# A change to a kernel

A Trainium2 kernel in raw Bass. Each change is traced through the code before it is run; then its result is given, and at the end why.

## The inputs

From the reference program:

~~~python
D_MODEL = 1024
BATCH = 1
SEQ = 256
DEPTH = 2
D_MIX = D_MODEL
MLSTM_HEADS = 4
MLSTM_DQK = D_MODEL // 8
MLSTM_DV = D_MODEL // 8
MLSTM_WIDTH = MLSTM_HEADS * MLSTM_DV
CONV_WIDTH = D_MIX - MLSTM_WIDTH
CONV_K = 3
CHUNK = 64
N_GROUPS = 4
EXPERTS_PER_GROUP = 4
TOP_K = 2
D_EXPERT = D_MODEL // 2
ALPHA = (2 * DEPTH) ** 0.25
BETA = (8 * DEPTH) ** -0.25
LN_EPS = 1e-5
IN_SIZES = (MLSTM_HEADS * MLSTM_DQK, MLSTM_HEADS * MLSTM_DQK, MLSTM_WIDTH, MLSTM_WIDTH,
            MLSTM_HEADS, MLSTM_HEADS, CONV_WIDTH, CONV_WIDTH, CONV_WIDTH)
D_IN = sum(IN_SIZES)
kernel_name = 'hybrid_mlstm_shortconv_hiermoe_deepnorm_adaln'
_drawn_inputs = setup_inputs
def setup_inputs(seed: int = 0) -> dict:
    key = jax.random.key(seed)
    ks = jax.random.split(key, 24)
    nrm = jax.random.normal
    H = MLSTM_HEADS
    G, E, F = N_GROUPS, EXPERTS_PER_GROUP, D_EXPERT
    x = nrm(ks[0], (BATCH, SEQ, D_MODEL), jnp.float32)
    c = nrm(ks[1], (BATCH, D_MODEL), jnp.float32)
    w_ada = nrm(ks[2], (DEPTH, D_MODEL, 6 * D_MODEL)) * (0.2 * D_MODEL ** -0.5)
    b_ada = 0.02 * nrm(ks[3], (DEPTH, 6 * D_MODEL))
    w_in = nrm(ks[4], (DEPTH, D_MODEL, D_IN)) * D_MODEL ** -0.5
    b_i = 0.1 * nrm(ks[5], (DEPTH, H))
    b_f = jnp.linspace(3.0, 6.0, H)[None, :] + 0.1 * nrm(ks[6], (DEPTH, H))
    b_gates = jnp.concatenate([b_i, b_f], axis=-1)
    mh_norm_w = 1.0 + 0.02 * nrm(ks[7], (DEPTH, MLSTM_WIDTH))
    w_conv = nrm(ks[8], (DEPTH, CONV_K, CONV_WIDTH)) * CONV_K ** -0.5
    w_out = nrm(ks[9], (DEPTH, D_MIX, D_MODEL)) * (BETA * D_MIX ** -0.5)
    ln1_g = 1.0 + 0.02 * nrm(ks[10], (DEPTH, D_MODEL))
    ln1_b = 0.02 * nrm(ks[11], (DEPTH, D_MODEL))
    w_grp = nrm(ks[12], (DEPTH, D_MODEL, G)) * D_MODEL ** -0.5
    b_grp = 0.01 * nrm(ks[13], (DEPTH, G))
    w_router = nrm(ks[14], (DEPTH, D_MODEL, G * E)) * D_MODEL ** -0.5
    b_router = 0.01 * nrm(ks[15], (DEPTH, G * E))
    w_gate = nrm(ks[16], (DEPTH, G, E, D_MODEL, F)) * D_MODEL ** -0.5
    w_up = nrm(ks[17], (DEPTH, G, E, D_MODEL, F)) * D_MODEL ** -0.5
    w_down = nrm(ks[18], (DEPTH, G, E, F, D_MODEL)) * (BETA * F ** -0.5)
    ln2_g = 1.0 + 0.02 * nrm(ks[19], (DEPTH, D_MODEL))
    ln2_b = 0.02 * nrm(ks[20], (DEPTH, D_MODEL))
    return {'x': x, 'c': c, 'w_ada': w_ada, 'b_ada': b_ada, 'w_in': w_in, 'b_gates': b_gates,
            'mh_norm_w': mh_norm_w, 'w_conv': w_conv, 'w_out': w_out, 'ln1_g': ln1_g,
            'ln1_b': ln1_b, 'w_grp': w_grp, 'b_grp': b_grp, 'w_router': w_router,
            'b_router': b_router, 'w_gate': w_gate, 'w_up': w_up, 'w_down': w_down,
            'ln2_g': ln2_g, 'ln2_b': ln2_b}
def setup_inputs(seed=0):
    import zlib
    import numpy as np
    out = dict(_drawn_inputs(seed))
    spreads = {}
    factors = {'mh_norm_w': 8.0, 'b_grp': 23.018, 'b_router': 20.486}
    for name, (base, spread) in spreads.items():
        noise = np.random.default_rng([zlib.crc32(name.encode()), seed]).standard_normal(out[name].shape)
        drawn = base * np.exp(spread * noise) if base else spread * noise
        out[name] = jnp.asarray(drawn.astype(out[name].dtype))
    for name, factor in factors.items():
        out[name] = (out[name] * factor).astype(out[name].dtype)
    return out
~~~

## The kernel

This version passes the check below. Parts that the changes do not touch are left out, as marked.

~~~python
from collections import deque
from contextlib import ExitStack
import concourse.bass as bass
from concourse import mybir
ACT = mybir.ActivationFunctionType
ALU = mybir.AluOpType
AX = mybir.AxisListType
F32 = mybir.dt.float32
BF16 = mybir.dt.bfloat16
I32 = mybir.dt.int32
P = 128
HEADS = 4
# ... lines 13 to 15 left out
def trunk_kernel(nc, x, c, w_ada, b_ada, w_in, b_gates, mh_norm_w, w_conv, w_out, ln1_g, ln1_b,
                 w_grp, b_grp, w_router, b_router, w_gate, w_up, w_down, ln2_g, ln2_b, out):
    _, SEQ, D = x.shape
    DEPTH = w_in.shape[0]
    G, E, _, F = w_gate.shape[1:]
    T = SEQ // P
    KC = D // P
# ... lines 23 to 26 left out
    EXPERTS = G * E
    PAIRS = EXPERTS // 2
# ... lines 29 to 34 left out
    COLS = 512
    STREAM = [[("ada", 0, i) for i in range(4)], []]
    STREAM[0] += [("proj", 0, 0), ("proj", 0, 1), ("ada", 1, 0), ("ada", 0, 4), ("ada", 0, 5), ("proj", 0, 2), ("ada", 0, 6),
                  ("ada", 0, 7), ("proj", 0, 3), ("ada", 0, 8), ("ada", 0, 9), ("proj", 0, 4), ("ada", 1, 1), ("proj", 0, 5),
                  ("proj", 0, 6), ("ada", 1, 2), ("ada", 0, 10), ("ada", 0, 11), ("wout", 0, 0), ("ada", 1, 3), ("wout", 0, 1)]
    STREAM[1] += [("proj", 1, 0), ("proj", 1, 1), ("ada", 1, 4), ("ada", 1, 5), ("proj", 1, 2), ("ada", 1, 6), ("ada", 1, 7),
                  ("proj", 1, 3), ("ada", 1, 8), ("ada", 1, 9), ("proj", 1, 4), ("proj", 1, 5), ("proj", 1, 6), ("ada", 1, 10),
# ... lines 42 to 67 left out
    with ctx:
# ... lines 69 to 72 left out
        bank = [ctx.enter_context(nc.psum_tensor(f"bank{i}", [P, COLS], F32)) for i in range(8)]
# ... lines 74 to 77 left out
        w_route_sb = sb("w_route_sb", [P, DEPTH, KC, G + EXPERTS])
        ident = sb("ident", [P, P])
        causal = sb("causal", [P, 3 * P])
        before = sb("before", [P, P], BF16)
# ... lines 82 to 84 left out
        ones = sb("ones", [P, P])
        partials = sb("partials", [P, P])
        fold = sb("fold", [P, G + EXPERTS])
# ... lines 88 to 92 left out
        zeros = sb("zeros", [P, COLS], BF16)
        b_gates_col = sb("b_gates_col", [8, DEPTH])
        b_route_row = sb("b_route_row", [P, DEPTH, G + EXPERTS])
# ... lines 96 to 108 left out
        part = bench[:, GATE2 - 4:KC, :]
        X = sb("X", [P, T, D])
# ... lines 111 to 145 left out
        logit = sb("logit", [P, T, G + EXPERTS])
# ... lines 147 to 155 left out
        tick = sb("tick", [P, 1])
        dif = sb("dif", [P, T, G + 1])
        dexp = sb("dexp", [P, T, G + 1])
        wsum = sb("wsum", [P, T, 3])
        comb = sb("comb", [P, T, EXPERTS])
        mask = sb("mask", [P, T, EXPERTS], BF16)
        pos = sb("pos", [P, T, EXPERTS])
        pmax = sb("pmax", [P, 1])
        pall = sb("pall", [1, 1])
        flag = sb("flag", [1, DEPTH], I32)
        disp = [ccT[:, i, :].rearrange("p (t s) -> p t s", t=T) for i in range(2)]
        dispw = [ccT[:, 2 + i, :].rearrange("p (t s) -> p t s", t=T) for i in range(2)]
        xg = [buf.rearrange("p h s -> p (h s)").rearrange("p (k s) -> p k s", k=KC)
# ... lines 169 to 175 stand in the diff
        sent = [hb[:, 1, i * SEQ:i * SEQ + P].bitcast(BF16) for i in range(2)]
        dn_parts = [expo[:, :, :].rearrange("p h s -> p (h s)")[:, i * COLS:(i + 1) * COLS].bitcast(BF16) for i in range(3)]
        landed = [sem(f"landed{i}") for i in range(RING + 1)]
        x_landed, x_late, first_rows = sem("x_landed"), sem("x_late"), sem("first_rows")
        c_landed = sem("c_landed")
        cols_landed = sem("cols_landed")
        small_landed = [sem(f"small_landed{l}") for l in range(DEPTH)]
        route_landed = sem("route_landed")
        rows_landed, head_landed = sem("rows_landed"), sem("head_landed")
        gate_landed = sem("gate_landed")
        consts = sem("consts")
        const_step = sem("const_step")
        dve_consts = sem("dve_consts")
        weighed, early_weighed = sem("weighed"), sem("early_weighed")
        cT_ready, cond_ready, cols_ready, cols_copied = sem("cT_ready"), sem("cond_ready"), sem("cols_ready"), sem("cols_copied")
        ada_sum, ada_part, in_ext, early_ext = sem("ada_sum"), sem("ada_part"), sem("in_ext"), sem("early_ext")
        moe_sum, moe_copied, moe_ext, row_ext = sem("moe_sum"), sem("moe_copied"), sem("moe_ext"), sem("row_ext")
        early_sum, early_copied = sem("early_sum"), sem("early_copied")
        mod_in_ready, mod_moe_ready, gate_row_ready = sem("mod_in_ready"), sem("mod_moe_ready"), sem("gate_row_ready")
# ... lines 195 to 203 left out
        logT_done, logT_copied, logit_done = sem("logT_done"), sem("logT_copied"), sem("logit_done")
# ... lines 205 to 210 left out
        cleared, seeded, y_block = sem("cleared"), sem("seeded"), sem("y_block")
        dve_step, act_step = sem("dve_step"), sem("act_step")
        stored = sem("stored")
        class ExpertSems:
            def __init__(self, tag):
# ... lines 216 to 222 left out
                self.sg = sem(f"silu_ready{tag}")
# ... lines 224 to 232 left out
        main = ExpertSems("")
# ... lines 234 to 238 left out
        def unit_source(unit):
            kind, l, i = unit
            w, col = {"ada": (w_ada, ADA_COL), "proj": (w_in, PROJ_COL), "wout": (w_out, [0, COLS])}[kind]
            return w[l].rearrange("(k p) n -> p k n", p=P)[:, :, col[i]:col[i] + COLS]
        def slot(unit):
            return SLOT[PLACE[unit]]
        def arrived(eng, kind, l, i):
            n = PLACE[kind, l, i]
            eng.wait_ge(landed[SLOT[n]], 16 * (USE[n] + 1))
        def expert_slots(l, p):
            return [SLOT[MOE[l] + 6 * p + j] for j in range(6)]
        def expert_arrived(eng, l, j, p):
            n = MOE[l] + 6 * p + j
            eng.wait_ge(landed[SLOT[n]], 16 * (USE[n] + 1))
        def weighed_sums(l, i):
            if i < 4:
# ... lines 255 to 261 stand in the diff
            return 8 * l + i - 3
        def blocks_before(u):
            return [4, 8, 10, 12, 16, 20, 24][u]
        def released(eng, n):
            if n not in UNIT_AT:
                l = DEPTH - 1 if n >= MOE[-1] else 0
                pair, j = divmod(n - MOE[l], 6)
                expert_released(eng, PAIRS * l + pair, j)
                return
            kind, l, i = UNIT_AT[n]
            if kind == "proj":
                eng.wait_ge(proj_done, NBLK * l + blocks_before(i))
            elif kind == "wout":
                eng.wait_ge(mix_done, 5 * l + (2, 5)[i])
# ... lines 276 to 281 left out
        def expert_released(eng, n, j):
            if j < 4:
                eng.wait_ge((main.gate, main.up)[j // 2], 2 * n + j % 2 + 1)
            else:
                eng.wait_ge(main.down, 3 * n + 2 * (j % 2) + 1)
        def expert_dma(eng, l, p, j, s, signal):
            rows = 4 if j < 4 else 2
            first = (l * EXPERTS + 2 * p) * (rows // 2)
# ... lines 290 to 307 left out
        def _(sp):
# ... lines 309 to 318 left out
            for l in range(DEPTH):
                for unit in STREAM[l]:
# ... lines 321 to 323 left out
                    if unit == ("proj", 0, 0):
                        for t in range(T):
                            sp.dma_start(X[:, t, :], x[0, t * P:(t + 1) * P, :]).then_inc((x_landed, x_late)[t], 16)
# ... lines 327 to 343 left out
                with sp.If(more != 0):
                    sp.wait_ge(main.down, 3 * PAIRS * (l + 1))
# ... lines 346 to 352 left out
            sp.dma_start(out[0, 0:P, :], X[:, 0, :]).then_inc(stored, 16)
            for cols, done in in_halves:
                sp.wait_ge(done, DEPTH + 1 if done is half_ready else 2 * T * DEPTH)
                sp.dma_start(out[0, P:SEQ, cols], X[:, 1, cols]).then_inc(stored, 16)
            sp.wait_ge(stored, 16 * 3)
        @block.gpsimd
        def _(pool):
# ... lines 360 to 371 left out
            def load_route(i):
                pool.dma_start(b_route_row[:, i, 0:G], b_grp[i].partition_broadcast(P)).then_inc(route_landed, 16)
                pool.dma_start(b_route_row[:, i, G:G + EXPERTS], b_router[i].partition_broadcast(P)).then_inc(route_landed, 16)
                for c in range(0, KC, 2):
                    o = rows_of(c).start
                    for w, n0, n1 in ((w_grp, 0, G), (w_router, G, G + EXPERTS)):
# ... lines 378 to 385 left out
            pool.memset(ones[:, :], 1.0).then_inc(const_step, 1)
# ... lines 387 to 411 left out
            for r in range(4):
                pool.wait_ge(const_step, 24 + r)
                select(fold[:, :], [[-1, G + EXPERTS]], -32 * r, 1, ALU.not_equal, 1.0).then_inc(const_step, 1)
            for l in range(DEPTH):
                if l:
                    pool.wait_ge(x_full, l)
                arrived(pool, "proj", l, 4 if l == 0 else 1)
                load_gate_row(l, 0)
                load_head_weight(l)
                if l == 0:
                    arrived(pool, "wout", l, 1)
                load_norm_rows(l, 0)
                if l == 0:
                    for i in range(DEPTH):
                        load_route(i)
                    for i in range(1, DEPTH):
                        load_gates(pool, i)
# ... lines 429 to 434 stand in the diff
            def stay_busy(n, bk=7):
                for _ in range(n):
                    pe.matmul(bank[bk][:, :], zeros[:, 0:P], zeros[:, :], start=True, stop=True)
            def ada_unit(i):
                if i >= 2:
                    pe.wait_ge(ada_part, i - 1)
                if i == 3:
                    pe.wait_ge(first_rows, 16)
                else:
                    arrived(pe, "ada", 0, i)
                w = ring[slot(("ada", 0, i))]
                for kc in range(KC):
                    g = kc % 4
                    if i == 3 and kc == 4:
                        arrived(pe, "ada", 0, i)
# ... lines 450 to 452 left out
            def columns(bk, i, rows, sums, done):
                for q in range(4):
# ... lines 455 to 458 left out
                    last = pe.matmul(bank[bk][:, to:to + 1], sums[:, cols], rows[:, 0:1], start=True, stop=True)
                last.then_inc(done, 1)
            def gate_row_half(l, i):
                pe.wait_ge(weighed, turn(l, i))
                pe.matmul(bank[4 + i % 2][:, :], ones[:, :], weighed_sums(l, i), start=True, stop=True).then_inc(row_ext, 1)
            def four_sums(bk, l, units, done):
                for g, i in enumerate(units):
                    last = pe.matmul(bank[bk][32 * g:32 * g + 32, :], ones[:, 0:32], weighed_sums(l, i),
                                     start=True, stop=True, tile_position=(0, 32 * g))
                last.then_inc(done, 1)
            def four_columns(bk, sums, pieces, done):
                for q, cols in enumerate(pieces):
                    last = pe.transpose(bank[bk][:, q * P:(q + 1) * P], sums[:, cols], ident[:, :])
                last.then_inc(done, 1)
# ... lines 473 to 482 left out
            def ada_units():
                for i in range(4):
# ... lines 485 to 487 left out
                    if i < 3:
                        stay_busy(3, 3)
# ... lines 490 to 492 left out
                    columns(6, i, partials, part[:, i % 2, :], in_ext)
                    if i < 3:
                        stay_busy(6, 3)
# ... lines 496 to 501 left out
            def transpose_half(t, ready, cols, order):
                for i, kc in enumerate(order):
                    if i % 4 == 0:
                        pe.wait_ge(*ready[i // 4])
                    last = pe.transpose(bank[2 * t + i // 4][:, (i % 4) * P:(i % 4 + 1) * P], X[:, t, cols(kc)], ident[:, :])
                    if i % 4 == 3:
                        last.then_inc(xT_ready, 1)
            def clear_quarters(bk):
                pe.matmul(bank[bk][:, 0:SEQ], zeros[:, 0:P], zeros[:, 0:SEQ], start=True, stop=False, skip_group_check=True)
            def in_quarters(bk, weights, done, tokens=slice(0, SEQ)):
                n = weights.shape[2]
                for kc in range(KC):
                    g = kc % 4
                    last = pe.matmul(bank[bk][32 * g:32 * g + n, tokens], weights[:, kc, :], uT[:, kc, tokens], start=False,
                                     stop=(kc >= 4), tile_position=(0, 32 * g), skip_group_check=True)
                last.then_inc(done, 1)
            def route_quarters(t):
                for i, kc in enumerate(by_half):
                    g = i % 4
                    last = pe.matmul(bank[6 - t][32 * g:32 * g + G + EXPERTS, 0:P], route_fold[:, kc, 0, :], uT[:, i, t * P:(t + 1) * P],
                                     start=False, stop=(i >= 4), tile_position=(0, 32 * g), skip_group_check=True)
                last.then_inc(logT_done, 1)
            def proj_block(l, u, b0, q):
                w = ring[slot(("proj", l, u))]
# ... lines 526 to 530 left out
            def proj_channels(l, u, b0):
                arrived(pe, "proj", l, u)
                for q in range(4):
                    proj_block(l, u, b0, q)
            def proj_tokens(l, u, b0):
                arrived(pe, "proj", l, u)
                w = ring[slot(("proj", l, u))]
                for t in range(T):
                    wait_block(l, b0 + t)
                    for kc in range(KC):
                        last = pe.matmul(bank[4 + (b0 + t) % 4][:, :], uT[:, kc, t * P:(t + 1) * P],
                                         w[:, kc, :], start=(kc == 0), stop=(kc == KC - 1))
                    last.then_inc(proj_done, 1)
            def gather(S, n, b):
                pe.wait_ge(S.disp, n + 1)
                if S is main and n % PAIRS:
                    pe.wait_ge(S.dn_left, n - 1)
# ... lines 548 to 554 stand in the diff
                                         start=(t == 0), stop=(t == T - 1))
                    if kc % 4 == 3:
                        last.then_inc(S.gath, 1)
            def gate_up(bk, b, s, here, done):
                for h in range(2):
                    here(h)
                    for k in range(4):
                        for j in range(2):
                            last = pe.matmul(bank[bk][CAP * j:CAP * (j + 1), :], xg[b][:, 4 * h + k, CAP * j:CAP * (j + 1)],
                                             ring[s[h]][:, 4 * j + k, :], start=(h == 0 and k == 0),
                                             stop=(h == 1 and k == 3), tile_position=(0, CAP * j))
                    last.then_inc(done, 1)
            def hidden_T(S, n):
                pe.wait_ge(S.hh, n + 1)
# ... lines 569 to 594 left out
            def combine(S, n, b, half, last_pair=False):
                if half == 0:
                    pe.wait_ge(S.cTc, n + 1)
                if S is main and not last_pair:
                    pe.wait_ge(dn_parted, 2 * (n - n // PAIRS) + half + 1)
                    for t in range(T):
                        for i in range(3):
                            last = pe.matmul(bank[2 * t + half][:, :], sent[b][:, t * P:(t + 1) * P],
                                             dn_parts[i][:, half * COLS:(half + 1) * COLS], start=False, stop=False,
                                             skip_group_check=True)
# ... lines 605 to 608 left out
                for t in range(T):
                    last = pe.matmul(bank[2 * t + half][:, :], combT[b][:, t * P:(t + 1) * P],
                                     dn[:, half * COLS:(half + 1) * COLS], start=False, stop=False,
                                     skip_group_check=True)
                    if last_pair:
                        last.then_inc(y_block, 1)
                if half and not last_pair:
                    last.then_inc(S.added, 1)
            def pair(l, p):
                n, b = PAIRS * l + p, p % 2
                s = expert_slots(l, p)
                def here(i):
                    pe.wait_ge((main.xg_act, main.xg_dve)[i], n + 1)
                    expert_arrived(pe, l, i, p)
                gate_up(4, b, s[0:2], here, main.gate)
                if p == 0:
                    pe.wait_ge(pmax_ready, l + 1)
                    pe.transpose(bank[5][0:1, 0:P], pmax[:, :], ident[:, :]).then_inc(pmaxT_done, 1)
                if p + 1 < PAIRS:
                    gather(main, n + 1, 1 - b)
# ... lines 629 to 634 stand in the diff
                    combine(main, n - 1, 1 - b, 0)
                if p + 1 < PAIRS:
                    pe.wait_ge(main.xg_act, n + 2)
                    pe.wait_ge(main.xg_dve, n + 2)
                else:
                    pe.wait_ge(main.dn_right, n)
                combine_T(main, n, b)
# ... lines 642 to 647 stand in the diff
            pe.wait_ge(consts, 1)
            pe.wait_ge(c_landed, 16)
            pe.transpose(bank[6][:, 256:256 + KC], c_rows, ident[0:KC, 0:KC]).then_inc(cT_ready, 1)
            pe.wait_ge(cond_ready, 1)
            stay_busy(10, 3)
            for l in range(DEPTH):
                straight = lambda kc: slice(kc * P, (kc + 1) * P)
                if l == 0:
                    ada_units()
                    transpose_half(1, [(x_late, 16)] * 2, straight, range(KC))
                else:
                    stay_busy(4, 5)
                    for t in range(T):
                        transpose_half(t, [(x_ready, 2 * T * l - T + t + 1), (hat_act, T * (l - 1) + t + 1)], straight, range(KC))
                stay_busy(4, 5)
# ... lines 663 to 667 left out
                arrived(pe, "proj", l, 0)
# ... lines 669 to 714 left out
                four_columns(3, moe_sums, even_odd, moe_ext)
# ... lines 716 to 724 left out
                for half in range(2):
                    arrived(pe, "wout", l, half)
                    w = ring[slot(("wout", l, half))]
                    for t in range(T):
                        if t and half:
                            pe.wait_ge(mod_moe_ready, 2 * l + 1)
                        for to, cols in out_pieces(t, half):
                            for kc in range(KC):
                                last = pe.matmul(to, mixT[:, kc, t * P:(t + 1) * P], w[:, kc, cols],
                                                 start=(kc == 0), stop=(kc == KC - 1))
                            last.then_inc(mix_done, 1)
                transpose_half(0, [(x_ready, 2 * T * l + 1)] * 2, rows_of, by_half)
                transpose_half(1, [(y_ready, 2 * l + 1), (y_ready, 2 * l + 2)], rows_of, by_half)
                for t in range(T):
                    pe.matmul(bank[6 - t][:, 0:P], zeros[:, 0:P], zeros[:, 0:P], start=True, stop=False, skip_group_check=True)
                pe.wait_ge(mod_moe_ready, 2 * l + 2)
                pe.wait_ge(uT_act, 11 * l + 10)
                route_quarters(0)
# ... lines 743 to 769 stand in the diff
                pe.matmul(bank[6][:, EXPERTS:2 * EXPERTS], all_ones[:, :], mask[:, 0, :],
                          start=False, stop=True, skip_group_check=True).then_inc(pos_done, 1)
                gate_row_half(l, GATE2 + 1)
                pe.wait_ge(x_ready, 2 * T * l + T)
                gather(main, PAIRS * l, 0)
                pe.wait_ge(gate_row_ready, 4 * l + 4)
                for p in range(PAIRS):
                    pair(l, p)
                for half in range(2):
                    combine(main, PAIRS * (l + 1) - 1, (PAIRS - 1) % 2, half, last_pair=True)
                more = pe.value_load(flag[0:1, l:l + 1])
                with pe.If(more != 0):
                    S = over[l]
                    s = range(RING)
# ... lines 784 to 798 left out
        def _(act):
            steps = [0]
            def link(ins):
                steps[0] += 1
                ins.then_inc(act_step, 1)
                act.wait_ge(act_step, steps[0])
            def ada_copies():
                for i in range(4):
# ... lines 807 to 809 left out
                    act.activation(part[:, i % 2, :], bank[4 + i % 2][:, :], ACT.Copy).then_inc(ada_part, 1)
# ... lines 811 to 815 left out
            def copy_half(l, t, half):
                act.wait_ge(xT_ready, 8 * l + 4 + 2 * t + half + 1)
                act.activation(uT[:, 4 * half:4 * half + 4, t * P:(t + 1) * P],
                               bank[2 * t + half][:, :].rearrange("p (q s) -> p q s", q=4), ACT.Copy).then_inc(uT_act, 1)
# ... lines 820 to 831 left out
            def silu(S, n):
                act.wait_ge(S.gate, 2 * n + 2)
                act.wait_ge(S.hh, n)
                act.activation(sg, bank[4][:, :], ACT.Silu).then_inc(S.sg, 1)
# ... lines 836 to 844 left out
            for l in range(DEPTH):
                if l == 0:
                    ada_copies()
                act.wait_ge(mod_in_ready, l + 1)
# ... lines 849 to 867 left out
                                   ACT.Copy).then_inc(proj_act, 1)
                for t in range(T):
                    act.wait_ge(proj_done, NBLK * l + 11 + t)
                    act.activation(o_sig[:, t, :], bank[6 + t][:, :], ACT.Exp, scale=-1.0).then_inc(proj_act, 1)
                for q in range(CH):
                    act.wait_ge(proj_done, NBLK * l + 13 + q)
                    act.activation(ccT[:, q, :], bank[4 + q][:, 0:SEQ], ACT.Copy).then_inc(proj_act, 1)
                rsqrt(0, T * HEADS, hvar_ready, l + 1, hrs_ready)
                act.wait_ge(moe_sum, l + 1)
                act.activation(moe_sums, bank[3][:, :], ACT.Copy).then_inc(moe_copied, 1)
                for b in range(2):
                    act.wait_ge(hT_done, 2 * l + b + 1)
                    act.activation(mixT[:, 2 * b:2 * b + 2, :], bank[4 + b][:, :].rearrange("p (h s) -> p h s", h=2),
                                   ACT.Copy).then_inc(hT_copied, 1)
# ... lines 882 to 889 stand in the diff
                                   bias=nmr[:, 1:2], scale=rstd[:, 1:2]).then_inc(done, 1)
                if l == 0:
                    act.wait_ge(early_sum, 1)
                    act.activation(early_sums, bank[7][:, :], ACT.Copy).then_inc(early_copied, 1)
                act.wait_ge(dif_ready, l + 1)
                act.activation(dexp[:, :, :], dif[:, :, :], ACT.Exp).then_inc(dexp_ready, 1)
                act.wait_ge(mod_moe_ready, 2 * l + 1)
                xg_half(main, PAIRS * l, 0)
                for p in range(PAIRS):
                    n = PAIRS * l + p
                    silu(main, n)
                    if p + 1 < PAIRS:
                        xg_half(main, n + 1, (p + 1) % 2)
                    copies(main, n)
# ... lines 904 to 914 left out
                if l + 1 < DEPTH:
                    for t in range(T):
                        act.wait_ge(nmr_ready, (T + 1) * l + t + 2)
                        act.activation(X[:, t, COLS:2 * COLS], bank[2 * t + 1][:, :], ACT.Identity,
                                       bias=nmr[:, t:t + 1], scale=rstd[:, t:t + 1]).then_inc(hat_act, 1)
        @block.vector
        def _(dve):
            steps = [0]
            def link(ins):
                steps[0] += 1
                ins.then_inc(dve_step, 1)
                dve.wait_ge(dve_step, steps[0])
# ... lines 927 to 941 left out
            def ada_weigh(l, i, first=0, end=KC):
                if first == 0:
                    arrived(dve, "ada", l, i)
                w, sums = ring[slot(("ada", l, i))], weighed_sums(l, i)
                for kc in range(first, end):
                    if kc == 0:
                        ins = dve.tensor_scalar(sums, w[:, 0, :], cond[:, 0, 0:1], None, ALU.mult)
                    else:
                        ins = dve.scalar_tensor_tensor(out=sums, in0=w[:, kc, :], scalar=cond[:, kc, 0:1], in1=sums,
# ... lines 951 to 970 left out
            def last_norm(l):
# ... lines 972 to 978 left out
                def centre(t):
                    for half in range(2):
                        cols = slice(half * COLS, (half + 1) * COLS)
                        last = dve.scalar_tensor_tensor(out=X[:, t, cols], in0=bank[2 * t + half][:, :], scalar=mv[:, t, 0:1],
                                                        in1=ln_g[:, cols], op0=ALU.subtract, op1=ALU.mult)
                    return last
                def finish(t):
                    for cols, done in ([(slice(0, D), x_ready)], in_halves)[t]:
                        dve.scalar_tensor_tensor(out=X[:, t, cols], in0=X[:, t, cols], scalar=rstd[:, t:t + 1],
# ... lines 988 to 992 left out
                if l + 1 < DEPTH:
                    for t in range(T):
# ... lines 995 to 997 left out
                        dve.tensor_scalar(X[:, t, 0:COLS], bank[2 * t][:, :], mv[:, t, 0:1], rstd[:, t:t + 1],
# ... lines 999 to 1005 left out
                newton(1, 1, rs_ready, T * (2 * l + 1) + 2)
                finish(1)
            def shift_scale(l, which, shift, scale, view, done):
                at = 3 * KC * which
                dve.tensor_tensor(view(mod[:, 2 * which, :]), shift, view(b_ada_col[:, l, at:at + KC]), ALU.add)
                last = dve.tensor_tensor(view(mod[:, 2 * which + 1, :]), scale, view(b_ada_col[:, l, at + KC:at + 2 * KC]), ALU.add)
                if l:
                    link(last)
                    link(dve.tensor_tensor(offset2[:, :], mod[:, 1, :], ln2_col[:, 1, :], ALU.mult))
                    dve.tensor_tensor(mod[:, 0, :], mod[:, 0, :], offset2[:, :], ALU.add)
                    last = dve.tensor_tensor(mod[:, 1, :], mod[:, 1, :], ln2_col[:, 0, :], ALU.mult)
                last.then_inc(done, 1)
            def first_shift_scale():
# ... lines 1019 to 1025 stand in the diff
                of = bank[3][:, :].rearrange("p (m j g r) -> p m g j r", m=2, j=2, g=4)[:, :, :, :, 0]
                view = lambda c: c.rearrange("p (m h j) -> p m h j", m=2, h=2)
                shift, scale, weight, offset = [b_ada_col[:, l, (3 + v) * KC:(4 + v) * KC] for v in range(4)]
                link(dve.tensor_tensor(view(scale2[:, :]), of[:, :, 2:4, :], view(scale), ALU.add))
                dve.tensor_tensor(mod[:, 3, :], scale2[:, :], weight, ALU.mult)
                dve.tensor_tensor(view(mod[:, 2, :]), of[:, :, 0:2, :], view(shift), ALU.add)
                link(dve.tensor_tensor(offset2[:, :], scale2[:, :], offset, ALU.mult))
                dve.tensor_tensor(mod[:, 2, :], mod[:, 2, :], offset2[:, :], ALU.add).then_inc(mod_moe_ready, 1)
            def route_columns(l):
                weights = w_route_sb[:, l, :, :]
                each = lambda v: mod[:, v, :].unsqueeze(2).to_broadcast([P, KC, G + EXPERTS])
# ... lines 1037 to 1043 stand in the diff
                        ours = slice(half * COLS + cols.start, half * COLS + cols.stop)
                        dve.wait_ge(mix_done, 5 * l + 2 * half + t + piece + 1)
                        link(dve.tensor_tensor(tmp[:, cols], mix, gate_row[:, ours], ALU.mult))
                        ins = dve.scalar_tensor_tensor(out=X[:, t, ours], in0=X[:, t, ours], scalar=ALPHA,
                                                       in1=tmp[:, cols], op0=ALU.mult, op1=ALU.add)
                        if t and cols.stop == COLS:
                            ins.then_inc(y_ready, 1)
                            dve.wait_ge(y_ready, 2 * l + half + 1)
                        else:
                            link(ins)
                        for q in range(ours.start // SEQ, ours.stop // SEQ):
                            last = dve.bn_stats(stats[:, t, q, :], X[:, t, q * SEQ:(q + 1) * SEQ])
                        if between and piece == 0:
                            between(l)
# ... lines 1058 to 1061 left out
                def finish():
                    newton(0, 1, rs_ready, 2 * T * l + 1)
                    dve.tensor_scalar(X[:, 0, :], X[:, 0, :], mv[:, 0, 0:1], rstd[:, 0:1],
# ... lines 1065 to 1081 left out
            def seed(l):
                dve.wait_ge(rows_landed, 16 * (4 * l + 2))
                dve.wait_ge(cleared, l + 1)
                dve.wait_ge(x_ready, 2 * T * l + T)
                for b in range(4):
                    cols = slice(b % 2 * COLS, (b % 2 + 1) * COLS)
                    link(dve.scalar_tensor_tensor(out=tmp[:, :], in0=X[:, b // 2, cols], scalar=ALPHA, in1=ln_g[:, cols],
# ... lines 1089 to 1094 left out
            def rebuild(l):
# ... lines 1096 to 1098 left out
                for t in range(T):
                    link(dve.tensor_tensor(X[:, t, :], X[:, t, :], ln_g[:, :], ALU.mult))
                    last = dve.tensor_tensor(X[:, t, :], X[:, t, :], ln_b[:, :], ALU.add)
# ... lines 1102 to 1128 left out
            def hidden(S, n):
                dve.wait_ge(S.sg, n + 1)
                dve.wait_ge(S.up, 2 * n + 2)
                dve.wait_ge(S.hT, n)
                dve.tensor_tensor(hh, sg, bank[5][:, :], ALU.mult).then_inc(S.hh, 1)
            def combine_copy(S, n, b):
                dve.wait_ge(S.cT, n + 1)
                dve.tensor_reduce(share[:, :], bank[7][:, 0:SEQ], AX.X, ALU.add)
                to = sent[b] if S is main and n % PAIRS < PAIRS - 1 else combT[b]
                dve.tensor_scalar(to, bank[7][:, 0:SEQ], 0.0, None, ALU.is_gt).then_inc(S.cTc, 1)
                dve.wait_ge(S.cTc, n + 1)
            def down_copy(S, n):
                for half, done in ((0, S.dn_left), (1, S.dn_right)):
                    cols = slice(half * COLS, (half + 1) * COLS)
                    dve.wait_ge(S.down, 3 * n + 2 + half)
                    dve.scalar_tensor_tensor(out=dn[:, cols], in0=bank[6 + half][:, :], scalar=share[:, 0:1],
                                             in1=gate_row[:, cols], op0=ALU.mult, op1=ALU.mult).then_inc(done, 1)
                    if S is main and n % PAIRS < PAIRS - 1:
                        dve.wait_ge(done, n + 1)
                        split([d[:, cols] for d in dn_parts], dn[:, cols], dn[:, cols]).then_inc(dn_parted, 1)
            dve.memset(zeros[:, :], 0.0)
# ... lines 1150 to 1157 left out
            for l in range(DEPTH):
# ... lines 1159 to 1178 left out
                dve.wait_ge(mod_in_ready, l + 1)
# ... lines 1180 to 1278 left out
                    for k in (1, 2):
                        link(dve.scalar_tensor_tensor(out=convT[:, :], in0=zT[:, q, k:k + SEQ], scalar=tap(k),
                                                      in1=convT[:, :], op0=ALU.mult, op1=ALU.add))
                    dve.wait_ge(proj_done, NBLK * l + 21 + q)
                    dve.tensor_tensor(mixT[:, CH + q, :], convT[:, :], bank[4 + q][:, 0:SEQ], ALU.mult).then_inc(proj_dve, 1)
                    dve.wait_ge(proj_dve, 8 * l + CH + q + 1)
                gate_rows(l, 0)
                for i in (GATE2, GATE2 + 1):
                    dve.wait_ge(row_ext, 4 * l + 2)
                    ada_weigh(l, i)
                    if i == GATE2:
                        moe_shift_scale(l)
                dve.wait_ge(gate_row_ready, 4 * l + 2)
                first_norm(l)
# ... lines 1293 to 1299 stand in the diff
                dve.scalar_tensor_tensor(out=route_offset[:, 1, :], in0=sums[:, 0, :], scalar=nmr[:, 1:2],
                                         in1=route_offset[:, 0, :], op0=ALU.mult, op1=ALU.add).then_inc(logT_copied, 1)
                dve.wait_ge(logT_copied, 3 * (l + 1))
                dve.wait_ge(logit_done, 3 * l + 2)
                dve.tensor_tensor(logit[:, 0, :], bank[6][:, SEQ:SEQ + G + EXPERTS], route_offset[:, 0, :], ALU.add)
                dve.wait_ge(logit_done, 3 * l + 3)
                link(dve.scalar_tensor_tensor(out=logit[:, 1, :], in0=bank[5][:, SEQ:SEQ + G + EXPERTS], scalar=rstd[:, 1:2],
                                              in1=route_offset[:, 1, :], op0=ALU.mult, op1=ALU.add))
                gl = logit[:, :, 0:G]
                el = logit[:, :, G:G + EXPERTS]
                rows = logit[:, :, :].rearrange("p t (n e) -> p (t n) e", e=E)
                N = T * (1 + G)
                link(dve.tensor_tensor(ahead[:, :, :, :], rows.unsqueeze(2).to_broadcast([P, N, E, E]),
# ... lines 1313 to 1315 left out
                dve.tensor_reduce(rank[:, :, :], ahead[:, :, :, :], AX.X, ALU.add)
                link(dve.tensor_reduce(behind[:, :, :], ahead[:, :, :, :].rearrange("p n i j -> p n j i"), AX.X, ALU.add))
                link(dve.tensor_tensor(rank[:, :, :], rank[:, :, :], behind[:, :, :], ALU.subtract))
                want = last_rank[:, :].unsqueeze(1).to_broadcast([P, N, E])
                dve.scalar_tensor_tensor(out=two[:, :, :, :].rearrange("p t n e -> p (t n) e"), in0=rank[:, :, :], scalar=-1.0,
                                         in1=want, op0=ALU.add, op1=ALU.is_le)
                link(dve.tensor_tensor(first[:, :, :, :].rearrange("p t n e -> p (t n) e"), rank[:, :, :], want, ALU.is_equal))
                group = first[:, :, 0, :].unsqueeze(3).to_broadcast([P, T, G, E])
                dve.tensor_tensor(mask[:, :, :].rearrange("p t (g e) -> p t g e", g=G), two[:, :, 1:1 + G, :], group,
                                  ALU.mult).then_inc(mask_ready, 1)
                dve.wait_ge(mask_ready, l + 1)
                dve.tensor_tensor(chosen1[:, :, :, :], first[:, :, 1:1 + G, :], group, ALU.mult)
                link(dve.tensor_reduce(best[:, :, 0:1], gl, AX.X, ALU.max))
                dve.tensor_tensor(dif[:, :, 0:G], gl, best[:, :, 0:1].to_broadcast([P, T, G]), ALU.subtract)
                link(dve.tensor_tensor(chosen2[:, :, :, :], mask[:, :, :].rearrange("p t (g e) -> p t g e", g=G),
                                       chosen1[:, :, :, :], ALU.subtract))
                dve.wait_ge(pos_done, l + 1)
# ... lines 1333 to 1340 stand in the diff
                flat = lambda a: a[:, :, :, :].rearrange("p t g e -> p t (g e)")
                dve.tensor_tensor(scored[:, :, 0, :], el, flat(chosen1), ALU.mult)
                link(dve.tensor_tensor(scored[:, :, 1, :], el, flat(chosen2), ALU.mult))
                link(dve.tensor_reduce(best[:, :, 1:3], scored, AX.X, ALU.add))
                dve.tensor_tensor(dif[:, :, G:G + 1], best[:, :, 2:3], best[:, :, 1:2], ALU.subtract).then_inc(dif_ready, 1)
                xg_half(main, PAIRS * l, 0)
                dve.wait_ge(dexp_ready, l + 1)
                dve.tensor_reduce(wsum[:, :, 0:1], dexp[:, :, 0:G], AX.X, ALU.add)
                link(dve.tensor_scalar(wsum[:, :, 1:2], dexp[:, :, G:G + 1], 1.0, None, ALU.add))
                link(dve.tensor_tensor(wsum[:, :, 0:1], wsum[:, :, 0:1], wsum[:, :, 1:2], ALU.mult))
                link(dve.reciprocal(wsum[:, :, 0:1], wsum[:, :, 0:1]))
                link(dve.tensor_tensor(comb[:, :, :], flat(chosen2), dexp[:, :, G:G + 1].to_broadcast([P, T, EXPERTS]), ALU.mult))
                link(dve.tensor_tensor(comb[:, :, :], comb[:, :, :], flat(chosen1), ALU.add))
                link(dve.tensor_tensor(comb[:, :, :], comb[:, :, :], wsum[:, :, 0:1].to_broadcast([P, T, EXPERTS]), ALU.mult))
                build_dispw(main, PAIRS * l, 0, 0)
                build(main, PAIRS * l + 1, 2, 1)
                for p in range(PAIRS):
                    n, b = PAIRS * l + p, p % 2
                    if p == 0:
                        seed(l)
                        dve.wait_ge(pmaxT_done, l + 1)
                        link(dve.tensor_reduce(pall[:, :], bank[5][0:1, 0:P], AX.X, ALU.max))
                        dve.tensor_scalar(flag[:, l:l + 1], pall[:, :], float(CAP), None, ALU.is_gt).then_inc(flag_ready, 1)
                    if p + 1 < PAIRS:
# ... lines 1365 to 1370 stand in the diff
                        gate_row_2(l)
                    down_copy(main, n)
                more = dve.value_load(flag[0:1, l:l + 1])
                with dve.If(more != 0):
                    S = over[l]
                    with dve.Fori(0, ROUNDS - 1) as r:
                        dve.wait_ge(S.disp, r * PAIRS)
                        dve.tensor_scalar(pos[:, :, :], pos[:, :, :], -float(CAP), None, ALU.add).then_inc(S.added, 1)
                        dve.wait_ge(S.added, (r + 1) * (PAIRS + 1) - PAIRS)
                        dve.memset(tick[:, :], 0.0)
                        with dve.Fori(0, PAIRS) as p:
                            n = r * PAIRS + p
                            dve.wait_ge(S.cT, n)
                            build(S, n, 2 * p, 0)
# ... lines 1385 to 1407 left out
~~~

## The check

Each version is built for the chip and then run in the instruction-level simulator with its race detector on. The run must end, and the outputs must be finite and agree with the reference within bounds. A version can fail by a data race, a semaphore race, a deadlock, NaN or inf, wrong values, a read of memory that it has not written, or a refusal by the build. The simulator fills memory that was never written with NaN and refuses most reads of bytes that still belong to an earlier tile.

## Change 1, to the kernel above

~~~diff
--- before.py
+++ after.py
@@ -169,7 +169,8 @@
               for buf in (qT[:, :, :], uT[:, 0:4, :])]
         dn = kT[:, :, :].rearrange("p h s -> p (h s)")
         route_fold = dn[:, 0:2 * KC * (G + EXPERTS)].rearrange("p (k v n) -> p k v n", k=KC, v=2)
-        route_offset = dn[:, 2 * KC * (G + EXPERTS):2 * (KC + 1) * (G + EXPERTS)].rearrange("p (t n) -> p t n", t=T)
+        route_sum = dn[:, 2 * KC * (G + EXPERTS):2 * (KC + 1) * (G + EXPERTS)]
+        route_offset = dn[:, 2 * (KC + 1) * (G + EXPERTS):2 * (KC + 2) * (G + EXPERTS)].rearrange("p (t n) -> p t n", t=T)
         sg, hh = o_sig[:, 0, :], o_sig[:, 1, :]
         hhT = hb[:, 0, :].rearrange("p (f s) -> p f s", f=FC)
         combT = [hb[:, 1, i * SEQ:(i + 1) * SEQ] for i in range(2)]
@@ -255,7 +256,7 @@
                 return part[:, i, :] if i < 2 else expo[:, :, :].rearrange("p h s -> p (h s)")[:, (i - 2) * COLS:(i - 1) * COLS]
             return acc[:, (i - 4) if i < GATE2 else (i - 8), :]
         moe_sums = expo[:, :, :].rearrange("p h s -> p (h s)")[:, 2 * COLS:3 * COLS]
-        early_sums = part[:, 0, :]
+        early_sums = moe_sums
         even_odd = [slice(h * SEQ + j, (h + 1) * SEQ, 2) for h in range(2) for j in range(2)]
         in_turn = [slice(q * P, (q + 1) * P) for q in range(4)]
         def turn(l, i):
@@ -429,6 +430,10 @@
                 pool.wait_ge(x_ready, 2 * T * l + T)
                 load_gate_row(l, 1)
                 pool.wait_ge(seeded, l + 1)
+                if l == 0:
+                    arrived(pool, "proj", 1, 0)
+                else:
+                    expert_arrived(pool, l, 5, PAIRS - 1)
                 load_norm_rows(l, 1)
         @block.tensor
         def _(pe):
@@ -548,7 +553,7 @@
                     pe.wait_ge(S.dn_right, n - 1)
                 for kc in range(KC):
                     if kc == 4 and S is main and n == 0:
-                        pe.wait_ge(mod_in_ready, 2)
+                        pe.wait_ge(early_copied, 1)
                     for t in range(T):
                         last = pe.matmul(bank[6 + kc // 4][:, (kc % 4) * P:(kc % 4 + 1) * P],
                                          X[:, t, rows_of(kc)], disp[b][:, t, :],
@@ -629,6 +634,9 @@
                 if p == 0:
                     pe.wait_ge(flag_ready, l + 1)
                 gate_up(5, b, s[2:4], lambda i: expert_arrived(pe, l, 2 + i, p), main.up)
+                if n == 0:
+                    pe.wait_ge(main.sg, 1)
+                    four_columns(4, early_sums, in_turn, early_ext)
                 if p == 1:
                     pe.wait_ge(seeded, l + 1)
                 if p:
@@ -642,6 +650,8 @@
                 hidden_T(main, n)
                 if p:
                     combine(main, n - 1, 1 - b, 1)
+                if n == 0:
+                    pe.wait_ge(mod_in_ready, 2)
                 down(main, n, s[4:6], lambda i: expert_arrived(pe, l, 4 + i, p))
             pe.wait_ge(dve_consts, 1)
             stay_busy(6, 3)
@@ -743,27 +753,21 @@
                 pe.wait_ge(uT_act, 11 * l + 11)
                 pe.wait_ge(uT_dve, 9 * l + 9)
                 route_quarters(1)
-                for kc in range(KC):
-                    last = pe.matmul(bank[0][:, 0:2 * (G + EXPERTS)], ones[:, :],
-                                     route_fold[:, kc, :, :].rearrange("p v n -> p (v n)"), start=(kc == 0), stop=(kc == KC - 1))
-                last.then_inc(logit_done, 1)
+                pe.matmul(bank[4][:, 0:2 * (G + EXPERTS)], ones[:, :], route_sum, start=True, stop=True).then_inc(logit_done, 1)
                 for t in range(T):
                     pe.wait_ge(logT_copied, 3 * l + t + 1)
                     pe.matmul(bank[6 - t][:, SEQ:SEQ + G + EXPERTS], quarters[:, t * P:(t + 1) * P],
                               fold[:, :], start=True, stop=True, skip_group_check=True).then_inc(logit_done, 1)
                 pe.wait_ge(logT_copied, 3 * (l + 1))
-                for b in range(4):
-                    last = pe.matmul(bank[b][:, :], zeros[:, 0:P], zeros[:, :], start=True, stop=False, skip_group_check=True)
-                last.then_inc(cleared, 1)
                 if l == 0:
                     pe.wait_ge(early_weighed, 4)
                     four_sums(7, 1, range(4), early_sum)
                 gate_row_half(l, GATE2)
-                if l == 0:
-                    pe.wait_ge(early_copied, 1)
-                    four_columns(7, early_sums, in_turn, early_ext)
-                else:
-                    stay_busy(5)
+                for b in range(4):
+                    last = pe.matmul(bank[b][:, :], zeros[:, 0:P], zeros[:, :], start=True, stop=False, skip_group_check=True)
+                last.then_inc(cleared, 1)
+                if l:
+                    stay_busy(3)
                 pe.wait_ge(mask_ready, l + 1)
                 pe.matmul(bank[6][:, 0:2 * EXPERTS], before[:, :], mask[:, :, :].rearrange("p t e -> p (t e)"),
                           start=True, stop=False, skip_group_check=True)
@@ -882,8 +886,8 @@
                 ln_rsqrt(l, 0, 0)
                 copy_half(l, 0, 0)
                 copy_half(l, 0, 1)
+                copy_half(l, 1, 1)
                 ln_rsqrt(l, 0, 1)
-                copy_half(l, 1, 1)
                 act.wait_ge(nmr_ready, (T + 1) * l + 1)
                 for cols, done in in_halves:
                     act.activation(X[:, 1, cols], X[:, 1, cols], ACT.Identity,
@@ -1019,7 +1023,7 @@
                 shift_scale(0, 0, bank[6][:, 0:KC], bank[6][:, KC:2 * KC], lambda c: c, mod_in_ready)
             def early_shift_scale():
                 dve.wait_ge(early_ext, 1)
-                of = bank[7][:, :].rearrange("p (q g r) -> p g q r", q=4, g=4)[:, :, :, 0]
+                of = bank[4][:, :].rearrange("p (q g r) -> p g q r", q=4, g=4)[:, :, :, 0]
                 shift_scale(1, 0, of[:, 0:2, :], of[:, 2:4, :], lambda c: c.rearrange("p (h q) -> p h q", h=2), mod_in_ready)
             def moe_shift_scale(l):
                 dve.wait_ge(moe_ext, l + 1)
@@ -1037,7 +1041,8 @@
                 dve.wait_ge(route_landed, 16 * 10 * DEPTH)
                 dve.wait_ge(mod_moe_ready, 2 * l + 1)
                 dve.tensor_tensor(route_fold[:, :, 0, :], weights, each(3), ALU.mult)
-                dve.tensor_tensor(route_fold[:, :, 1, :], weights, each(2), ALU.mult).then_inc(mod_moe_ready, 1)
+                link(dve.tensor_tensor(route_fold[:, :, 1, :], weights, each(2), ALU.mult))
+                dve.tensor_reduce(route_sum, route_fold[:, :, :, :].rearrange("p k v n -> p (v n) k"), AX.X, ALU.add).then_inc(mod_moe_ready, 1)
             def first_norm(l):
                 def add(t, half, between=None):
                     for piece, (mix, cols) in enumerate(out_pieces(t, half)):
@@ -1293,7 +1298,7 @@
                 for t in range(T):
                     dve.wait_ge(logT_done, T * l + t + 1)
                     dve.tensor_copy(quarters[:, t * P:(t + 1) * P], bank[6 - t][:, 0:P]).then_inc(logT_copied, 1)
-                sums = bank[0][:, 0:2 * (G + EXPERTS)].rearrange("p (v n) -> p v n", v=2)
+                sums = bank[4][:, 0:2 * (G + EXPERTS)].rearrange("p (v n) -> p v n", v=2)
                 dve.wait_ge(logit_done, 3 * l + 1)
                 link(dve.tensor_tensor(route_offset[:, 0, :], sums[:, 1, :], b_route_row[:, l, :], ALU.add))
                 dve.wait_ge(nmr_ready, (T + 1) * l + 1)
@@ -1333,8 +1338,6 @@
                 link(dve.scalar_tensor_tensor(out=pos[:, :, :], in0=bank[6][:, 0:2 * EXPERTS].rearrange("p (t e) -> p t e", t=T),
                                               scalar=1.0, in1=mask[:, :, :], op0=ALU.add, op1=ALU.mult))
                 build_disp(main, 0, 0)
-                if l == 0:
-                    early_shift_scale()
                 dve.tensor_reduce(pmax[:, :], pos[:, :, :].rearrange("p t e -> p (t e)"), AX.X, ALU.max).then_inc(pmax_ready, 1)
                 gate_rows(l, 1)
                 scored = ahead[:, 0:2 * T * 2, :, :].rearrange("p (t v n) i j -> p t v (n i j)", t=T, v=2)[:, :, :, 0:EXPERTS]
@@ -1365,6 +1368,8 @@
                         xg_half(main, n + 1, 1 - b)
                     hidden(main, n)
                     combine_copy(main, n, b)
+                    if n == 0:
+                        early_shift_scale()
                     if p + 2 < PAIRS:
                         build(main, n + 2, 2 * p + 4, b)
                     if p == 0:
~~~

### Trace

1. The hunks, in order.
- `route_sum` takes `dn` columns 320:360 (KC=8, G+EXPERTS=20). `route_offset` moves to 360:400.
- `early_sums` moves from `part[:, 0, :]` to `moe_sums`, `expo` columns 1024:1536.
- Pool waits on a weight arrival before `load_norm_rows(l, 1)`.
- In `gather` for n=0, kc=4, the wait becomes `early_copied` instead of `mod_in_ready`.
- In pair 0 of layer 0, `four_columns` goes to bank 4 after `main.sg`. A wait for `mod_in_ready` 2 stands before `down`.
- The route sum becomes one matmul into bank 4 instead of eight into bank 0. The clear of banks 0..3 moves below `gate_row_half(l, GATE2)`, and the bank 7 transposes go.
- ACT runs `copy_half(l, 1, 1)` before `ln_rsqrt(l, 0, 1)`.
- DVE: `early_shift_scale` reads bank 4, `route_columns` gains a reduce, `sums` reads bank 4, and the early call moves into pair 0 after `combine_copy`.

2. `route_sum`: who writes it, and is the operand legal? `route_fold` is `(k v n)`, 8 by 2 by 20, so the view `p (v n) k` has 40 columns of stride 1 and 8 terms of stride 40. v and n merge because v steps 20. The reduce over X gives [128, 40], matching columns 320:360. It overlaps neither the fold (0:320) nor the offset (360:400). `dn` spans at least the 1024 columns that `down_copy` writes.

3. Is the reduce ordered after both products? The v=1 product is inside `link`, which waits for its completion. The v=0 product precedes it on the same queue, and the Trainium skill's ScalarE/VectorE queue description is strict FIFO. Its VectorE page describes a stale read only for adjacent instructions without a wait; here one intervening operation and a semaphore wait stand between. The increment of `mod_moe_ready` has moved to the reduce, so PE's `pe.wait_ge(mod_moe_ready, 2 * l + 2)` covers `route_sum`. The count stays at two per layer.

4. Same value? Old: the sum over kc of `ones` transposed times `route_fold[kc]`. New: `ones` transposed times the sum over kc. Only the rounding order differs, and `fold` and `quarters` are untouched.

5. Bank 4 for the sums: could DVE still read mixer output or a gate row there? The `transpose_half(1, ...)` call earlier on PE waits `y_ready` 2l+2, which DVE gives in the last `add`, after linked reads of every mix piece. `gate_rows(l, 0)` stands before `first_norm` on DVE. So earlier contents have been consumed. The reader takes `logit_done` 3l+1, still the first of three increments. The next writer, `gate_row_half(l, GATE2)` (bank 4, the even half), comes after `logT_copied` 3(l+1). That third increment is on the instruction reading `sums[:, 0, :]`, and the `sums[:, 1, :]` read was linked. Closed.

6. The clear of banks 0..3 moved later. `start=True` over each full bank needs earlier readers done. `uT_act` 11l+11 and `uT_dve` 9l+9 are waited before `route_quarters(1)`. Bank 0 no longer holds sums. `seed` waits `cleared`, and PE issues the clear before pair 0, so the later clear closes no cycle. For l=1 `stay_busy(3)` writes only bank 7, ahead of the gather that uses it.

7. Does ACT's swapped order deadlock? `copy_half(l, 1, 1)` waits `xT_ready` 8l+8, from PE's transposes of X[:, 1], which need `y_ready` 2l+2, from DVE's adds. The printed `finish()` for row 0 needs `rs_ready` 2Tl+1, given by `ln_rsqrt(l, 0, 0)`, still earlier on ACT. The increment of `y_ready` precedes the row 1 statistics from which `ln_rsqrt(l, 0, 1)` draws. The transposes do not need the second rsqrt. The in-place rescale of X[:, 1] still follows both, so its read by the transposes is finished. The order of `uT_act` increments among the three copies is unchanged.

8. `early_sums` in `expo` 1024:1536. `four_sums(7, 1, range(4))` reads part 0 and 1 and `expo` 0:1024, so the new destination is disjoint from its inputs. Its older occupant was read by `four_columns(3, moe_sums, ...)`, earlier on PE than the matmul that raises `early_sum`. Does `dn_parts[2]`, which is the same bytes, overwrite it too soon? `down_copy(main, 0)` waits for `S.down` 2. PE issues that down after the transposes, and PE matmuls complete in program order by the skill's TensorE page. Closed.

9. Bank 7 in the first gather. kc 4..7 overwrite what ACT copies from `bank[7]`. `pe.wait_ge(early_copied, 1)` stands before kc=4, and ACT makes that copy before its wait for `dif_ready`, so it needs nothing PE has yet to give.

10. Bank 4 in pair 0. `gate_up(4)` fills it, `silu` reads it and raises `main.sg`, and PE waits `main.sg` 1 before `four_columns(4, ...)`. The silu needs `gate` 2 and `hh` 0, both available. DVE then runs `hidden`, `combine_copy`, `early_shift_scale`. These need `up` 2, the cT of `combine_T` and `early_ext`. PE issues all of them before the wait for `mod_in_ready` 2, and `hidden_T` needs `hh` 1, given before the early call. The sequence has no cycle.

11. Is bank 4 rewritten before DVE has read it? PE's next visible write there is `gate_up(4)` of pair 1, after the `mod_in_ready` 2 wait. `hidden_T` runs before that wait, and its bank is in a part left out. If it were bank 4 there would be a race; the printed lines do not show that. The layout `(q g r)` with q of 128 and r of 32 fits the four transposes as it fitted bank 7. `mod[:, 0:2]` was last used by layer 0's projection input copies, long complete; layer 1 waits `mod_in_ready` 2.

12. Pool's new waits. For l=0, `proj` (1,0) must land. Its slot is freed by expert progress, `main.gate`, `up` or `down`, none of which needs the second norm rows; these serve after the last combine. If overflow happens, SP's visible branch waits on `main.down` 24, also free of them. For l=1, n is MOE[1]+47, the last expert piece, freed by earlier pairs. Pool already waits on `landed` this way. `rows_landed` totals do not change, and the wait only delays the DMA.

13. Forecast. No visible line gives a fault. The riskiest new access is the bank 4 use by `four_columns` and `early_shift_scale`, closed in front by `pe.wait_ge(main.sg, 1)` and behind by `pe.wait_ge(mod_in_ready, 2)`. The remaining doubt is the unprinted bank of `hidden_T`, which would make a data race. A pass is expected.

Verdict before the run: it passes the check (chance of passing: 77 in 100).

### Result

The version passed the check.

## Why change 1 passed

A near version deadlocked:

~~~text
DeadlockException: Deadlock detected!
simulate(): machine quiescent with 48 timeline(s) still parked — deadlock:
  core 0 I-1144: parked on SemWait { wait: SyncWait { sync_type: semaphore, id: 137, ant_name: Some("mod_in_ready"), wait_mode: sem_ge_imm, wait_value: Some(2), wait_reg: None }, receive_overhead_ns: 29 }
  core 0 I-122: parked on SemWait { wait: SyncWait { sync_type: semaphore, id: 197, ant_name: Some("gate_done"), wait_mode: sem_ge_imm, wait_value: Some(1), wait_reg: None }, receive_overhead_ns: 0 }
[cut]
~~~

From that version to this one:

~~~diff
--- before.py
+++ after.py
@@ -554,5 +554,5 @@
                 for kc in range(KC):
                     if kc == 4 and S is main and n == 0:
-                        pe.wait_ge(mod_in_ready, 2)
+                        pe.wait_ge(early_copied, 1)
                     for t in range(T):
                         last = pe.matmul(bank[6 + kc // 4][:, (kc % 4) * P:(kc % 4 + 1) * P],
@@ -637,5 +637,4 @@
                 if n == 0:
                     pe.wait_ge(main.sg, 1)
-                    pe.wait_ge(early_copied, 1)
                     four_columns(4, early_sums, in_turn, early_ext)
                 if p == 1:
~~~

The riskiest point is PE's order around `gather(main, PAIRS * l, 0)`. Layer 1's shift and scale now follow this chain: `four_columns(4, early_sums, in_turn, early_ext)` inside `pair(0, 0)`, then DVE's `early_shift_scale`, which raises `mod_in_ready` to 2. The first gather precedes that pair on PE.

The near version still had `pe.wait_ge(mod_in_ready, 2)` at kc 4. PE would wait there for an increment that needs `early_ext`, which PE raises only later. Its message shows a wait on `mod_in_ready` for 2. The parked wait on `gate_done` for 1 is likely the slot release wait in `expert_released`, which asks for `main.gate` 2 * n + j % 2 + 1, so 1 for the first piece of pair 0; silu's own wait there is for 2. It is held up because `gate_up` of pair 0 is also behind the gather; the semaphore's definition is not printed.

Here the gather waits for `early_copied` 1 instead. ACT gives it after `early_sum`, which PE has already raised. That one wait keeps bank 7 from being overwritten before ACT's copy and orders the later transposes after the write of `early_sums`. The wait for `mod_in_ready` 2 stands after the transposes, combine_T and hidden_T, before `down`. The deciding rule comes from the code and the message: an in-order engine must not wait for an increment that depends on its own later instruction.

On a chip. No chip run of this version is shown, and a pass in the simulator leaves that open.

The trace in hindsight. The forecast was right. Steps 9 and 10 decided it: the gather's `early_copied` needs nothing still to come from PE, and the `mod_in_ready` wait comes after everything DVE needs. Step 9 closed only the overwriting of bank 7; the same wait also protects the transposes' read of `early_sums`, which the trace did not state. The pass settles step 11's doubt for the simulator: no conflict between `hidden_T` and DVE's read of bank 4 was reported. Step 12 rested partly on unprinted slot tables; step 11 left the bank of `hidden_T` open.

To carry over. When a producer is moved later on an engine's queue, check every wait on its result, and on results derived from it, that the same engine issues earlier; each must be moved or replaced by one that still protects the buffer being reused.
